# A change to a kernel

A Trainium2 kernel in Tile. Each change is traced through the code before it is run; then its result is given, and at the end why.

## The inputs

From the reference program:

~~~python
D_MODEL = 1024
BATCH = 1
SEQ = 512
DEPTH = 2
GRID_W = 64
CTX_LEN = 256
HEAD_DIM = 64
N_Q_HEADS = 8
N_KV_HEADS = 2
ATTN_WIDTH = N_Q_HEADS * HEAD_DIM
KV_WIDTH = 2 * N_KV_HEADS * HEAD_DIM
CONV_CH = D_MODEL - ATTN_WIDTH
CONF_K = 31
ROPE_AXIS_DIM = HEAD_DIM // 2
ROPE_THETA = 10000.0
Q_BLOCK = 128
EVEN_IN = ATTN_WIDTH + KV_WIDTH + 2 * CONV_CH
SC_K = 3
N_EXPERTS = 16
EC_CAPACITY = 2
EXPERT_FF = 1024
N_MOD = 6
EPS = 1e-6
N_EVEN = (DEPTH + 1) // 2
N_ODD = DEPTH // 2
kernel_name = "hybrid_attn_conformer_shortconv_ec_moe_dit"
_drawn_inputs = setup_inputs
def setup_inputs(seed: int = 0) -> dict:
    key = jax.random.key(seed)
    ks = iter(jax.random.split(key, 32))
    def nrm(shape, s):
        return jax.random.normal(next(ks), shape, jnp.float32) * s
    def gain(shape):
        return 1.0 + nrm(shape, 0.1)
    L, D, E, F = DEPTH, D_MODEL, N_EXPERTS, EXPERT_FF
    return {
        "x": nrm((BATCH, SEQ, D), 1.0),
        "c": nrm((BATCH, D), 1.0),
        "ctx": nrm((BATCH, CTX_LEN, D), 1.0),
        "c_ctx": nrm((D,), 1.0),
        "ada_w": nrm((L, D, N_MOD * D), 0.5 * D ** -0.5),
        "ada_b": nrm((L, N_MOD * D), 0.1),
        "norm1_g": gain((L, D)),
        "norm2_g": gain((L, D)),
        "ev_w_in": nrm((N_EVEN, D, EVEN_IN), D ** -0.5),
        "ev_q_g": gain((N_EVEN, HEAD_DIM)),
        "ev_k_g": gain((N_EVEN, HEAD_DIM)),
        "ev_conv_w": nrm((N_EVEN, CONF_K, CONV_CH), CONF_K ** -0.5),
        "ev_conv_b": nrm((N_EVEN, CONV_CH), 0.02),
        "ev_ln_g": gain((N_EVEN, CONV_CH)),
        "ev_ln_b": nrm((N_EVEN, CONV_CH), 0.02),
        "ev_w_out": nrm((N_EVEN, ATTN_WIDTH + CONV_CH, D), (ATTN_WIDTH + CONV_CH) ** -0.5),
        "sc_w_in": nrm((N_ODD, D, 3 * D), D ** -0.5),
        "sc_conv_w": nrm((N_ODD, SC_K, D), SC_K ** -0.5),
        "sc_w_out": nrm((N_ODD, D, D), D ** -0.5),
        "moe_w_r": nrm((L, D, E), D ** -0.5),
        "moe_w_gate": nrm((L, E, D, F), D ** -0.5),
        "moe_w_up": nrm((L, E, D, F), D ** -0.5),
        "moe_w_down": nrm((L, E, F, D), F ** -0.5),
        "final_g": gain((D,)),
    }
def setup_inputs(seed=0):
    import zlib
    import numpy as np
    out = dict(_drawn_inputs(seed))
    spreads = {}
    factors = {'ctx': 5.438,
     'ev_q_g': 8.0,
     'ev_k_g': 8.0,
     'ev_conv_b': 8.0,
     'ev_ln_g': 2.944,
     'ev_ln_b': 8.0}
    for name, (base, spread) in spreads.items():
        noise = np.random.default_rng([zlib.crc32(name.encode()), seed]).standard_normal(out[name].shape)
        drawn = base * np.exp(spread * noise) if base else spread * noise
        out[name] = jnp.asarray(drawn.astype(out[name].dtype))
    for name, factor in factors.items():
        out[name] = (out[name] * factor).astype(out[name].dtype)
    return out
~~~

## The kernel

This version passes the check below.

~~~python
from contextlib import ExitStack
import concourse.bass as bass
import concourse.tile as tile
from concourse import mybir
from concourse.masks import make_identity
from concourse._compat import with_exitstack
F32 = mybir.dt.float32
F32R = mybir.dt.float32r
I32 = mybir.dt.int32
U32 = mybir.dt.uint32
AF = mybir.ActivationFunctionType
OP = mybir.AluOpType
AX = mybir.AxisListType
D = 1024
S = 512
KD = D // 128
NT = S // 128
NCTX = 2
NE = 16
EPS = 1e-6
TAPS = 31
PADW = 544
@with_exitstack
def backbone(ctx, tc, x, c, cx, c_ctx, ada_w, ada_b, norm1_g, norm2_g, ev_w_in, ev_q_g, ev_k_g,
             ev_conv_w, ev_conv_b, ev_ln_g, ev_ln_b, ev_w_out, sc_w_in, sc_conv_w, sc_w_out,
             moe_w_r, moe_w_gate, moe_w_up, moe_w_down, final_g, rope_cos, rope_sin, out):
    nc = tc.nc
    pe, act, dve, pool = nc.tensor, nc.scalar, nc.vector, nc.gpsimd
    ctx.enter_context(tc.manual_schedule())
    keep = ctx.enter_context(tc.tile_pool(name="keep", bufs=1))
    ringp = ctx.enter_context(tc.tile_pool(name="ringp", bufs=4))
    bigp = ctx.enter_context(tc.tile_pool(name="bigp", bufs=9))
    wp = ctx.enter_context(tc.tile_pool(name="wp", bufs=3))
    tp = ctx.enter_context(tc.tile_pool(name="tp", bufs=11))
    pp = ctx.enter_context(tc.tile_pool(name="pp", bufs=5))
    sp = ctx.enter_context(tc.tile_pool(name="sp", bufs=4))
    psum = ctx.enter_context(tc.tile_pool(name="psum", bufs=1, space=bass.MemoryType.PSUM))
    cnt = [0]
    def nm(p):
        cnt[0] += 1
        return f"{p}{cnt[0]}"
    def T(shape, dt=F32):
        return tp.tile(shape, dt, tag="t", name=nm("t"))
    def BIG(shape, dt=F32):
        return bigp.tile(shape, dt, tag="big", name=nm("big"))
    def W(shape, dt=F32):
        return wp.tile(shape, dt, tag="w", name=nm("w"))
    def P3(shape, dt=F32):
        return pp.tile(shape, dt, tag="p", name=nm("p"))
    def C4(shape, dt=F32):
        return tp.tile(shape, dt, tag="t", name=nm("t"))
    def RING(shape):
        return ringp.tile(shape, F32, tag="ring", name=nm("ring"))
    slots = [0]
    def SLOT(shape):
        slots[0] += 1
        i = (slots[0] - 1) % 14
        return RING(shape) if i < 4 else W(shape) if i < 7 else BIG(shape)
    def PA(shape):
        return psum.tile(shape, F32, tag="pa", name=nm("pa"), bufs=2)
    def PB(shape):
        return psum.tile(shape, F32, tag="pb", name=nm("pb"), bufs=4)
    def SM(shape, dt=F32, tag="sm", bufs=24):
        return sp.tile(shape, dt, tag=tag, name=nm("sm"), bufs=bufs)
    def K(shape, name, dt=F32):
        return keep.tile(shape, dt, tag=name, name=name)
    def bcast_rows(src, n):
        return bass.AP(tensor=src.tensor, offset=src.offset, ap=[[0, 128], [1, n]])
    hall = K([128, NT, D], "hall")
    h = [hall[:, t] for t in range(NT)]
    for t in range(NT):
        nc.sync.dma_start(h[t], x[0, t * 128:(t + 1) * 128, :])
    va = T([128, 128])
    act.dma_start(va[0:96], ada_b.rearrange("l (j p) -> (l j) p", p=128))
    act.dma_start(va[96:112], norm1_g.rearrange("l (j p) -> (l j) p", p=128))
    act.dma_start(va[112:128], norm2_g.rearrange("l (j p) -> (l j) p", p=128))
    vb = T([128, 128])
    act.dma_start(vb[36:44], c.rearrange("l (j p) -> (l j) p", p=128))
    act.dma_start(vb[44:52], c_ctx.rearrange("(j p) -> j p", p=128))
    act.dma_start(vb[0:4], ev_conv_b.rearrange("l (j p) -> (l j) p", p=128))
    act.dma_start(vb[4:8], ev_ln_g.rearrange("l (j p) -> (l j) p", p=128))
    act.dma_start(vb[8:12], ev_ln_b.rearrange("l (j p) -> (l j) p", p=128))
    act.dma_start(vb[12:36], sc_conv_w.rearrange("l k (j p) -> (l k j) p", p=128))
    vc = T([128, 128])
    act.dma_start(vc[0:124], ev_conv_w.rearrange("l k (j p) -> (l k j) p", p=128))
    qkg = K([128, 128], "qkg")
    pool.dma_start(qkg[:, 0:64], bcast_rows(ev_q_g, 64))
    pool.dma_start(qkg[:, 64:128], bcast_rows(ev_k_g, 64))
    cst = K([128, 2, NT, 32], "cst")
    pool.dma_start(cst[:, 0], rope_cos.rearrange("(t p) f -> p t f", p=128))
    pool.dma_start(cst[:, 1], rope_sin.rearrange("(t p) f -> p t f", p=128))
    wr = K([128, 2, KD, NE], "wr")
    for l in range(2):
        pool.dma_start(wr[:, l], moe_w_r[l].rearrange("(k p) e -> p k e", p=128))
    wra = K([128, KD, 32], "wra")
    pool.memset(wra, 0.0)
    ident = K([128, 128], "ident")
    make_identity(nc, ident)
    ones = K([128, 128], "ones")
    dve.memset(ones, 1.0)
    G5 = K([128, D], "G5")
    iota = K([128, S], "iota")
    pool.iota(iota, pattern=[[1, S]], base=0, channel_multiplier=0, allow_small_or_imprecise_dtypes=True)
    def vec_T(src, n, name):
        p = PB([128, 128])
        pe.transpose(p[:, 0:n], src[0:n, :], ident[0:n, 0:n])
        dst = K([128, n], name)
        dve.tensor_copy(dst, p[:, 0:n])
        return dst
    vbT = vec_T(vb, 52, "vbT")
    vaT = vec_T(va, 128, "vaT")
    vcT = vec_T(vc, 124, "vcT")
    csil = K([128, KD, 32], "csil")
    dve.memset(csil, 0.0)
    act.activation(csil[:, :, 0], vbT[:, 36:44], AF.Silu)
    act.activation(csil[:, :, 1], vbT[:, 44:52], AF.Silu)
    mT = [[K([128, 48], f"mT{l}{b}") for b in range(2)] for l in range(2)]
    def ada_finish(l, r, ps):
        st = T([128, 4, 128])
        act.copy(st, ps.rearrange("p (a b) -> p a b", b=128))
        pt = PB([128, 4, 4, 32])
        for cb in range(4):
            pe.transpose(pt[:, cb], st[:, cb, :], ident)
        for b in range(2 if l == 0 and r == 0 else 1):
            dve.tensor_tensor(
                mT[l][b][:, r * 16:(r + 1) * 16].rearrange("p (g a) -> p a g", a=4),
                pt[:, :, :, b],
                vaT[:, l * 48 + r * 16:l * 48 + (r + 1) * 16].rearrange("p (g a) -> p a g", a=4),
                op=OP.add)
    def ada_chunk(l, r, k):
        w = RING([128, 2048])
        nc.sync.dma_start(w, ada_w[l, k * 128:(k + 1) * 128, r * 2048:(r + 1) * 2048])
        return w
    def ada_vec_steps(l, rounds):
        for r in rounds:
            acc = [C4([128, 512]) for _ in range(4)]
            for k in range(KD):
                w = ada_chunk(l, r, k)
                for g in range(4):
                    wg = w[:, g * 512:(g + 1) * 512]
                    if k == 0:
                        dve.tensor_scalar(acc[g], wg, csil[:, k, 0:1], None, op0=OP.mult)
                    else:
                        dve.scalar_tensor_tensor(acc[g], wg, csil[:, k, 0:1], acc[g], op0=OP.mult, op1=OP.add)
                yield
            yield
            ps = PB([128, 512])
            for g in range(4):
                pe.matmul(ps[32 * g:32 * g + 32, :], ones[:, 0:32], acc[g], start=True, stop=True,
                          tile_position=(0, 32 * g))
            ada_finish(l, r, ps)
    def ada_steps(jobs, ahead):
        ws = {}
        ps = None
        for i, (l, r, k) in enumerate(jobs):
            for n in range(i, min(i + ahead + 1, len(jobs))):
                if n not in ws:
                    ws[n] = ada_chunk(*jobs[n])
            w = ws.pop(i)
            if k == 0:
                ps = PB([128, 512])
            for g in range(4):
                pe.matmul(ps[32 * g:32 * g + 32, :], csil[:, k, :], w[:, g * 512:(g + 1) * 512],
                          start=(k == 0), stop=(k == KD - 1), tile_position=(0, 32 * g))
            if k == KD - 1:
                ada_finish(l, r, ps)
            yield
    def mod_scale(l, b, g0, s0, name):
        a = K([128, KD], name)
        dve.scalar_tensor_tensor(a, mT[l][b][:, s0 * 8:s0 * 8 + 8], 1.0, vaT[:, g0:g0 + 8],
                                 op0=OP.add, op1=OP.mult)
        return a
    def row_bcast(col, dst):
        for half in range(2):
            p = PB([128, 4, 128])
            for j in range(4):
                dg = T([128, 128])
                dve.tensor_scalar(dg, ident, col[:, half * 4 + j:half * 4 + j + 1], None, op0=OP.mult)
                pe.matmul(p[:, j], ones, dg, start=True, stop=True)
            act.copy(dst[half], p.rearrange("p a b -> p (a b)"))
    def gate_rows(l):
        G2 = [C4([128, 512]) for _ in range(2)]
        row_bcast(mT[l][0][:, 16:24], G2)
        return G2
    def router_setup(l):
        a2 = mod_scale(l, 0, 112 + l * 8, 4, f"a2_{l}")
        sh2 = mT[l][0][:, 24:32]
        for k in range(KD):
            pool.tensor_scalar(wra[:, k, 0:NE], wr[:, l, k], a2[:, k:k + 1], None, op0=OP.mult)
        pc = PB([128, NE])
        for k in range(KD):
            pe.matmul(pc, sh2[:, k:k + 1].to_broadcast([128, 128]), wr[:, l, k], start=(k == 0), stop=(k == KD - 1))
        cb = SM([128, NE])
        dve.tensor_copy(cb, pc)
        return a2, sh2, cb
    def newton(v, ss, inv, n):
        dve.tensor_scalar(v, ss, inv, EPS, op0=OP.mult, op1=OP.add)
        ii = SM([128, n], I32, tag=f"nt{n}", bufs=4)
        dve.tensor_scalar(ii, v.bitcast(I32), 1, None, op0=OP.logical_shift_right)
        y = SM([128, n], tag=f"nt{n}", bufs=4)
        dve.tensor_scalar(y.bitcast(I32), ii, -1.0, float(0x5F3759DF), op0=OP.mult, op1=OP.add)
        dve.tensor_scalar(v, v, -0.5, None, op0=OP.mult)
        t = SM([128, n], tag=f"nt{n}", bufs=4)
        for _ in range(3):
            dve.tensor_tensor(t, y, y, op=OP.mult)
            dve.tensor_tensor(t, t, v, op=OP.mult)
            dve.scalar_tensor_tensor(y, t, 1.5, y, op0=OP.add, op1=OP.mult)
        return y
    def rms_rstd(tiles):
        n = len(tiles)
        ss = SM([128, n])
        for i, a in enumerate(tiles):
            junk = PA([128, D])
            act.activation(junk, a, AF.Square, accum_out=ss[:, i:i + 1])
        v = SM([128, n], tag=f"nt{n}", bufs=4)
        return newton(v, ss, 1.0 / D, n)
    def normalise(tiles, dst):
        rstd = rms_rstd(tiles)
        for i, a in enumerate(tiles):
            dve.tensor_scalar(dst[i], a, rstd[:, i:i + 1], None, op0=OP.mult)
    def split(hi, lo, src):
        act.copy(hi, src)
        pool.tensor_tensor(lo, src, hi.bitcast(F32), op=OP.subtract)
    def norm_T(xr, n, a, sh, hi, lo, hook=None, ks=range(KD), lag=2):
        w = n * 128
        for k in ks:
            p = PB([128, w])
            for t in range(n):
                pe.transpose(p[:, t * 128:(t + 1) * 128], xr[t][:, k * 128:(k + 1) * 128], ident)
            f = T([128, w])
            act.activation(f, p, AF.Identity, scale=a[:, k:k + 1], bias=sh[:, k:k + 1])
            dve.tensor_copy(hi(k), f)
            (pool if k % 2 else dve).tensor_tensor(lo(k), f, hi(k).bitcast(F32), op=OP.subtract)
            if hook and k >= lag:
                hook(k - lag)
        if hook:
            for k in range(KD - lag, KD):
                hook(k)
    def mm3(o, terms, first=True, last=True):
        n = len(terms)
        for i, (ah, al, bh, bl) in enumerate(terms):
            pe.matmul(o, ah, bh, start=first and i == 0, stop=False)
            pe.matmul(o, ah, bl, start=False, stop=False)
            pe.matmul(o, al, bh, start=False, stop=last and i == n - 1)
    def load_piece(src, c0, slot=None):
        w = (slot or RING)([128, KD, 256])
        nc.sync.dma_start(w, src[:, c0:c0 + 256].rearrange("(k p) n -> p k n", p=128))
        return w
    def split_cols(w, j):
        hl = W([128, 2, KD, 128], F32R)
        split(hl[:, 0], hl[:, 1], w[:, :, j * 128:(j + 1) * 128])
        return hl[:, 0], hl[:, 1]
    def split_rows(w, kh):
        hl = W([128, 2, 4, 256], F32R)
        split(hl[:, 0], hl[:, 1], w[:, kh * 4:(kh + 1) * 4, :])
        return hl[:, 0], hl[:, 1]
    def run_units(units, ahead=2, done=None):
        done = done or {}
        for i in range(min(ahead, len(units))):
            if i not in done:
                done[i] = units[i][0]()
        for i, (_, run) in enumerate(units):
            if i + ahead < len(units):
                done[i + ahead] = units[i + ahead][0]()
            run(done.pop(i))
    def chan_mm(p, w, Hh, Hl, mid=None):
        for kh in range(2):
            mm3(p, [(w[0][:, k], w[1][:, k], Hh[k], Hl[k]) for k in range(kh * 4, kh * 4 + 4)],
                first=(kh == 0), last=(kh == 1))
            if kh == 0 and mid:
                mid()
    def tok_mm(p, w, kh, Zh, Zl, n, mid=None):
        for t in range(n):
            ts_ = slice(t * 128, (t + 1) * 128)
            mm3(p[:, t], [(Zh[kh * 4 + k][:, ts_], Zl[kh * 4 + k][:, ts_], w[0][:, k], w[1][:, k])
                          for k in range(4)], first=(kh == 0 and t % 2 == 0), last=(kh == 1 and t % 2 == 1))
    xr = [BIG([128, 2, D]) for _ in range(2)]
    xr1 = [xr[t // 2][:, t % 2] for t in range(NT)]
    normalise(h, xr1)
    for _ in ada_steps([(0, 0, k) for k in range(KD)], 0):
        pass
    adas = ada_steps([(0, r, k) for r in (1, 2) for k in range(KD)] + [(1, 0, k) for k in range(KD)], 2)
    def fill(n):
        for _ in range(n):
            next(adas, None)
    a1 = mod_scale(0, 0, 96, 1, "a1_0")
    ac = mod_scale(0, 1, 96, 1, "ac_0")
    win = ev_w_in[0]
    pu0 = load_piece(win, 768, BIG)
    pg0 = load_piece(win, 1280, BIG)
    hc = BIG([128, 2, D])
    nc.sync.dma_start(hc, cx[0].rearrange("(t p) d -> p t d", p=128))
    hch = [hc[:, t] for t in range(NCTX)]
    hnh = [BIG([128, 4, S], F32R) for _ in range(2)]
    hnl = [BIG([128, 4, S], F32R) for _ in range(2)]
    Hh = [hnh[k // 4][:, k % 4] for k in range(KD)]
    Hl = [hnl[k // 4][:, k % 4] for k in range(KD)]
    raws = {"u0": pu0, "g0": pg0}
    first = {}
    def first_mm(p, w):
        def f(k):
            mm3(p, [(w[0][:, k], w[1][:, k], Hh[k], Hl[k])], first=(k == 0), last=(k == KD - 1))
        return f
    first[0] = split_cols(raws["u0"], 0)
    first_p = PB([128, S])
    norm_T(xr1, NT, a1, mT[0][0][:, 0:8], lambda k: Hh[k], lambda k: Hl[k], first_mm(first_p, first[0]))
    gpads = [None] * 4
    accs = [None] * 4
    def conv_steps():
        for j in range(4):
            while gpads[j] is None:
                yield
            pair = [C4([128, S]), C4([128, S])]
            gp = gpads[j]
            accs[j] = pair[0]
            dve.tensor_scalar(pair[0], gp[:, 0:S], vcT[:, j:j + 1], vbT[:, j:j + 1], op0=OP.mult, op1=OP.add)
            dve.tensor_scalar(pair[1], gp[:, 1:1 + S], vcT[:, 4 + j:5 + j], None, op0=OP.mult)
            yield
            for k in range(2, TAPS):
                acc = pair[k % 2]
                dve.scalar_tensor_tensor(acc, gp[:, k:k + S], vcT[:, k * 4 + j:k * 4 + j + 1], acc,
                                         op0=OP.mult, op1=OP.add)
                yield
            dve.tensor_tensor(pair[0], pair[0], pair[1], op=OP.add)
            yield
    conv = conv_steps()
    def taps(n):
        for _ in range(n):
            next(conv, None)
    qt = BIG([128, NT, 512])
    kvt = BIG([128, NT + NCTX, 256])
    ck = {}
    def need(name, c0):
        def f():
            raws[name] = load_piece(win, c0)
        return f
    def glu_units(j):
        def run_u(w):
            if j == 0:
                ck["u"] = first_p
                return
            ck["u"] = PB([128, S])
            chan_mm(ck["u"], w, Hh, Hl)
        def run_g(w):
            psg = PB([128, S])
            chan_mm(psg, w, Hh, Hl)
            sg = T([128, S])
            act.activation(sg, psg, AF.Sigmoid)
            gp = gpads[j] = C4([128, PADW])
            pool.memset(gp[:, 0:15], 0.0)
            pool.memset(gp[:, 15 + S:PADW], 0.0)
            dve.tensor_tensor(gp[:, 15:15 + S], ck["u"], sg, op=OP.mult)
        return [(lambda: split_cols(raws[f"u{j // 2}"], j % 2), run_u),
                (lambda: split_cols(raws[f"g{j // 2}"], j % 2), run_g)]
    def ctx_prep():
        xc = BIG([128, 2, D])
        xc1 = [xc[:, t] for t in range(NCTX)]
        normalise(hch, xc1)
        ck["h"] = BIG([128, KD, 256], F32R)
        ck["l"] = BIG([128, KD, 256], F32R)
        def flip_ctx(k):
            norm_T(xc1, NCTX, ac, mT[0][1][:, 0:8], lambda k: ck["h"][:, k], lambda k: ck["l"][:, k], ks=[k])
        return [lambda k=k: flip_ctx(k) for k in range(KD)]
    def kv_unit(kh):
        def run(w):
            if kh == 0:
                ck["p"] = PA([128, NT, 256])
                ck["c"] = PA([128, NCTX, 256])
            tok_mm(ck["p"], w, kh, Hh, Hl, NT)
            tok_mm(ck["c"], w, kh, [ck["h"][:, k] for k in range(KD)], [ck["l"][:, k] for k in range(KD)], NCTX)
            if kh == 1:
                act.copy(kvt[:, 0:NT], ck["p"])
                act.copy(kvt[:, NT:NT + NCTX], ck["c"])
        return (lambda: split_rows(raws["kv"], kh), run)
    def q_unit(i, kh):
        def run(w):
            if kh == 0:
                ck["p"] = PA([128, NT, 256])
            tok_mm(ck["p"], w, kh, Hh, Hl, NT)
            if kh == 1:
                act.copy(qt[:, :, i * 256:(i + 1) * 256], ck["p"])
        return (lambda: split_rows(raws[f"q{i}"], kh), run)
    rs = {}
    def head_rstd(tag, srcs, nhead):
        n = len(srcs) * nhead
        ss = SM([128, n], tag=f"ss{tag}", bufs=1)
        for t, a in enumerate(srcs):
            sq = T([128, nhead, 64])
            act.activation(sq, a.rearrange("p (a b) -> p a b", b=64), AF.Square)
            dve.tensor_reduce(ss[:, t * nhead:(t + 1) * nhead], sq, axis=AX.X, op=OP.add)
        vv = SM([128, n], tag=f"nt{tag}", bufs=1)
        rs[tag] = SM([128, n], tag=f"rs{tag}", bufs=1)
        dve.tensor_copy(rs[tag], newton(vv, ss, 1.0 / 64, n))
    def k_stats():
        head_rstd("k", [kvt[:, t, 0:128] for t in range(NT + NCTX)], 2)
    def q_stats(half):
        head_rstd(f"q{half}", [qt[:, t, half * 256:(half + 1) * 256] for t in range(NT)], 4)
    tabs = []
    def rope_tables():
        for i in range(2):
            tb = G5[:, i * 512:(i + 1) * 512].rearrange("p (a b c) -> p a b c", a=4, b=NT)
            g1 = qkg[:, i * 64:i * 64 + 32]
            g2 = qkg[:, i * 64 + 32:i * 64 + 64]
            for n_, (cs, g) in enumerate(((0, g1), (1, g2), (0, g2), (1, g1))):
                pool.tensor_tensor(tb[:, n_], cst[:, cs], g[:, None, :].to_broadcast([128, NT, 32]), op=OP.mult)
            tabs.append(tb)
    def rope(x1, x2, tb, u, d1, d2):
        pool.tensor_tensor(u[0], x1, tb[0], op=OP.mult)
        pool.tensor_tensor(u[1], x2, tb[1], op=OP.mult)
        pool.tensor_tensor(u[2], x2, tb[2], op=OP.mult)
        pool.tensor_tensor(u[3], x1, tb[3], op=OP.mult)
        pool.tensor_tensor(d1, u[0], u[1], op=OP.subtract)
        pool.tensor_tensor(d2, u[2], u[3], op=OP.add)
    KA = BIG([128, 2, (NT + NCTX) * 128], F32R)
    KB = BIG([128, 2, (NT + NCTX) * 128], F32R)
    dve.tensor_copy(KB[64:96], ones[64:96, 0:1][:, :, None].to_broadcast([32, 2, (NT + NCTX) * 128]))
    QT = [BIG([128, 4, S], F32R) for _ in range(2)]
    NK = NT + NCTX
    def k_prep():
        kn = P3([128, NK, 2, 64])
        dve.tensor_tensor(kn, kvt[:, :, 0:128].rearrange("p t (a b) -> p t a b", b=64),
                          rs["k"].rearrange("p (t a) -> p t a", a=2)[:, :, :, None].to_broadcast([128, NK, 2, 64]),
                          op=OP.mult)
        kr = P3([128, NK, 2, 64])
        dve.tensor_tensor(kr[:, NT:].rearrange("p t a b -> p (t a) b"), kn[:, NT:].rearrange("p t a b -> p (t a) b"),
                          qkg[:, 64:128][:, None, :].to_broadcast([128, 2 * NCTX, 64]), op=OP.mult)
        for a in range(2):
            u = T([128, 4, NT, 32])
            rope(kn[:, 0:NT, a, 0:32], kn[:, 0:NT, a, 32:64], [tabs[1][:, i] for i in range(4)],
                 [u[:, i] for i in range(4)], kr[:, 0:NT, a, 0:32], kr[:, 0:NT, a, 32:64])
        def halves_k(t):
            k2 = T([128, 2, 2, 2, 64], F32R)
            src = kr[:, t][:, :, None, :].to_broadcast([128, 2, 2, 64])
            dve.tensor_copy(k2[:, :, 0], src)
            dve.tensor_tensor(k2[:, :, 1], src, k2[:, :, 0].bitcast(F32), op=OP.subtract)
            return lambda: flip_k(t, k2)
        def flip_k(t, k2):
            p = PB([128, 2, 2, 128])
            for kv in range(2):
                for i in range(2):
                    pe.transpose(p[:, kv, i], k2[:, kv, i].bitcast(F32).rearrange("p a b -> p (a b)"), ident)
            act.copy(KA[:, :, t * 128:(t + 1) * 128], p[:, :, 0])
            act.copy(KB[0:64, :, t * 128:(t + 1) * 128], p[0:64, :, 1])
        return [lambda t=t: halves_k(t) for t in range(NK)]
    def q_prep(t, half):
        hs = slice(half * 4, half * 4 + 4)
        qq = P3([128, 2, 4, 64])
        qn, qr = qq[:, 0], qq[:, 1]
        dve.tensor_tensor(qn, qt[:, t].rearrange("p (a b) -> p a b", b=64)[:, hs],
                          rs[f"q{half}"][:, t * 4:t * 4 + 4][:, :, None].to_broadcast([128, 4, 64]), op=OP.mult)
        u = T([128, 4, 4, 32])
        rope(qn[:, :, 0:32], qn[:, :, 32:64], [tabs[0][:, i, t][:, None, :].to_broadcast([128, 4, 32]) for i in range(4)],
             [u[:, i] for i in range(4)], qr[:, :, 0:32], qr[:, :, 32:64])
        def halves_q():
            q2 = T([128, 4, 2, 64], F32R)
            dve.tensor_copy(q2[:, :, 0], qr)
            dve.tensor_tensor(q2[:, :, 1], qr, q2[:, :, 0].bitcast(F32), op=OP.subtract)
            return lambda: flip_q(q2)
        def flip_q(q2):
            p = PB([128, 4, 128])
            for i in range(4):
                pe.transpose(p[:, i], q2[:, i].bitcast(F32).rearrange("p a b -> p (a b)"), ident)
            act.copy(QT[half][:, :, t * 128:(t + 1) * 128], p)
        return halves_q
    units = (glu_units(0) + glu_units(1) + [kv_unit(0), kv_unit(1), q_unit(0, 0), q_unit(0, 1)] + glu_units(2)
             + [q_unit(1, 0), q_unit(1, 1)] + glu_units(3))
    later = []
    def advance(limit=None):
        todo = later[:limit]
        del later[:len(todo)]
        new = []
        for f in todo:
            g = f()
            if g:
                new += g if isinstance(g, list) else [g]
        later.extend(new)
    hooks = {0: [need("kv", 512), ctx_prep], 1: [need("q0", 0), rope_tables], 3: [need("u1", 1024)],
             4: [need("g1", 1536)], 5: [k_stats, k_prep], 6: [need("q1", 256)],
             7: [lambda: q_stats(0), lambda: q_prep(0, 0), lambda: q_prep(1, 0)],
             8: [lambda: q_prep(2, 0), lambda: q_prep(3, 0)],
             11: [lambda: q_stats(1)], 12: [lambda: q_prep(0, 1), lambda: q_prep(1, 1)]}
    def wrap(i, u):
        def run(w):
            fill(1)
            u[1](w)
            advance(4)
            for f in hooks.get(i, []):
                g = f()
                if g:
                    later.extend(g if isinstance(g, list) else [g])
            taps(9 if i < 12 else 5)
        return (u[0], run)
    run_units([wrap(i, u) for i, u in enumerate(units)], done=first)
    mh = BIG([128, 4, S], F32R)
    ml = BIG([128, 4, S], F32R)
    gh = BIG([128, 4, S], F32R)
    gl = BIG([128, 4, S], F32R)
    def ln_steps():
        pm = PB([128, S])
        for j in range(4):
            pe.matmul(pm, ones, accs[j], start=(j == 0), stop=(j == 3))
        yield
        pv = None
        for j in range(4):
            dve.scalar_tensor_tensor(accs[j], pm, -1.0 / S, accs[j], op0=OP.mult, op1=OP.add)
            if j % 2:
                yield
        pv = PB([128, NT])
        for j in range(4):
            sq = T([128, S])
            act.activation(sq, accs[j], AF.Square)
            for t in range(NT):
                pe.matmul(pv[:, t:t + 1], sq[:, t * 128:(t + 1) * 128], ones[:, 0:1], start=(j == 0 and t == 0),
                          stop=(j == 3 and t == 3))
            yield
        rstd = newton(SM([128, NT], tag="nt4", bufs=4), pv, 1.0 / S, NT)
        yield
        yy = PB([128, S])
        for t in range(NT):
            dg = T([128, 128])
            dve.tensor_scalar(dg, ident, rstd[:, t:t + 1], None, op0=OP.mult)
            pe.matmul(yy[:, t * 128:(t + 1) * 128], ones, dg, start=True, stop=True)
        yield
        for j in range(4):
            dve.tensor_tensor(accs[j], accs[j], yy, op=OP.mult)
            yield
        yield "tail"
        for j in range(4):
            act.activation(accs[j], accs[j], AF.Silu, scale=vbT[:, 4 + j:5 + j], bias=vbT[:, 8 + j:9 + j])
            act.copy(gh[:, j], accs[j])
            dve.tensor_tensor(gl[:, j], accs[j], gh[:, j].bitcast(F32), op=OP.subtract)
    ln = ln_steps()
    NP = 4
    mm = [K([128, NT, 32], f"mm{i}") for i in range(2)]
    for m_ in mm:
        pool.memset(m_, 0.0)
    msk = K([128, 2], "msk")
    pool.memset(msk, 0.0)
    pool.memset(msk[64:68, 1:2], 1.0)
    pool.memset(msk[64:66, 1:2], 0.0)
    pool.memset(msk[64:66, 0:1], 1.0)
    mx, sb, qb, pts, pos, acc = {}, {}, {}, {}, {}, {}
    def score(pr, n_, t):
        hh = 2 * pr + n_
        g = hh // 4
        ts_ = slice(t * 128, (t + 1) * 128)
        if n_ == 0 and t == 0:
            mx[pr] = SM([128, 2, 2, NT], bufs=2, tag="mx")
        if t == 0:
            qb[hh] = T([128, S], F32R)
            pool.tensor_copy(qb[hh][0:64], QT[g][0:64, hh % 4].bitcast(F32))
        def mm2(o, ks_):
            pe.matmul(o, QT[g][:, hh % 4, ts_], KA[:, g, ks_], start=True, stop=False)
            pe.matmul(o, QT[g][0:64, hh % 4, ts_], KB[0:64, g, ks_], start=False, stop=True)
        sa = PB([128, S])
        mm2(sa, slice(0, S))
        dve.tensor_reduce(mx[pr][:, n_, 0, t:t + 1], sa, axis=AX.X, op=OP.max)
        if t % 2 == 0:
            sb[hh] = PB([128, 2, 256])
        mm2(sb[hh][:, t % 2], slice(S, NK * 128))
        if t % 2:
            dve.tensor_reduce(mx[pr][:, n_, 1, t - 1:t + 1], sb[hh], axis=AX.X, op=OP.max)
    def max_rows(pr):
        m_ = mm[pr % 2]
        v = mx[pr]
        dve.tensor_tensor(v[:, :, 0], v[:, :, 0], v[:, :, 1], op=OP.max)
        hi = m_[:, :, 0:4].rearrange("p t (n w) -> p n w t", w=2)
        dve.tensor_scalar(hi[:, :, 0].bitcast(F32R), v[:, :, 0], -1.0, None, op0=OP.mult)
        dve.scalar_tensor_tensor(hi[:, :, 1].bitcast(F32R), v[:, :, 0], -1.0, hi[:, :, 0], op0=OP.mult,
                                 op1=OP.subtract)
        p = PB([128, S])
        for t in range(NT):
            pe.matmul(p[64:96, t * 128:(t + 1) * 128], m_[:, t], ident, start=True, stop=True, tile_position=(0, 64))
        for n_ in range(2):
            act.activation(qb[2 * pr + n_][64:96], p[64:96], AF.Copy, scale=msk[64:96, n_:n_ + 1])
    def score_T(pr, kt):
        g = pr // 2
        ks_ = slice(kt * 128, (kt + 1) * 128)
        p = PA([128, 2, S])
        for n_ in range(2):
            hh = 2 * pr + n_
            pe.matmul(p[:, n_], KA[:, g, ks_], QT[g][:, hh % 4], start=True, stop=False)
            pe.matmul(p[:, n_], KB[0:96, g, ks_], qb[hh][0:96], start=False, stop=True)
        pts[pr, kt] = P3([128, 2, S])
        act.activation(pts[pr, kt], p, AF.Exp, scale=0.125)
    def apply_v(pr, kt):
        g = pr // 2
        if kt == 0:
            pos[pr] = PB([128, S])
            acc[pr] = P3([128, 2, S])
        po = pos[pr]
        pt = pts[pr, kt]
        for n_ in range(2):
            pe.matmul(po[64 * n_:64 * n_ + 64], kvt[:, kt, 128 + g * 64:192 + g * 64], pt[:, n_],
                      start=(kt == 0), stop=(kt == NK - 1), tile_position=(0, 64 * n_))
        if kt:
            pool.tensor_tensor(acc[pr], pts[pr, 0] if kt == 1 else acc[pr], pt, op=OP.add)
    def attn_out(pr):
        rr = PB([128, S])
        for n_ in range(2):
            pe.matmul(rr[64 * n_:64 * n_ + 64], ones[:, 0:64], acc[pr][:, n_], start=True, stop=True,
                      tile_position=(0, 64 * n_))
        rb = T([128, S])
        dve.reciprocal(rb, rr)
        o = T([128, S])
        dve.tensor_tensor(o, pos[pr], rb, op=OP.mult)
        act.copy(mh[:, pr], o)
        dve.tensor_tensor(ml[:, pr], o, mh[:, pr].bitcast(F32), op=OP.subtract)
    NM = NP * NK
    wout = {}
    plan = {}
    def at(m, f, *args):
        plan.setdefault(m, []).append((f, args))
    for pr in range(NP):
        for i, o_ in enumerate((-8, -7, -7, -6, -5, -5, -4, -3)):
            at(pr * NK + o_, score, pr, i // 4, i % 4)
        at(pr * NK - 2, max_rows, pr)
        at(pr * NK + NK + 1, attn_out, pr)
    def woven(m):
        advance(2)
        if m < 11:
            taps(2)
            fill(1)
        if m == 11:
            taps(124)
        if m >= 11 and "tail" not in wout:
            if next(ln) == "tail":
                wout["tail"] = True
        if m == 15:
            wout["G2"] = gate_rows(0)
        if m == 16:
            wout["r"] = router_setup(0)
        if m == 18:
            wout[0] = load_piece(ev_w_out[0], 0)
            wout[1] = load_piece(ev_w_out[0], 256)
            wout["s"] = {n_: split_rows(wout[n_], 0) for n_ in range(2)}
    for m in range(-8, NM + 2):
        if -1 <= m < NM - 1:
            score_T((m + 1) // NK, (m + 1) % NK)
        for f, args in plan.get(m, ()):
            f(*args)
        if m in (-4, -2):
            later.append(q_prep(m // 2 + 4, 1))
        if m < 0:
            advance(1)
        elif m < NM:
            apply_v(m // NK, m % NK)
            woven(m)
    fill(48)
    for _ in ln:
        pass
    def out_proj(l, wout, zh, zl, ow, G2, before=(), done=None):
        ssp = SM([128, 4, NT], tag="ssp", bufs=1)
        pa = {}
        ps = {}
        def unit(i, kh):
            def prep():
                if i not in ow:
                    ow[i] = load_piece(wout, i * 256)
                return split_rows(ow[i], kh)
            def run(w):
                cs = slice(i * 256, (i + 1) * 256)
                if kh == 0:
                    pa[i] = PA([128, NT, 256])
                tok_mm(pa[i], w, kh, zh, zl, NT)
                for f, j in after.get((i, kh), ()):
                    f(j)
                if kh == 0:
                    return
                o = [T([128, 2, 256]) for _ in range(2)]
                for th in range(2):
                    dve.tensor_tensor(o[th], pa[i][:, 2 * th:2 * th + 2],
                                      G2()[i // 2][:, (i % 2) * 256:(i % 2) * 256 + 256][:, None, :].to_broadcast([128, 2, 256]), op=OP.mult)
                    dve.tensor_tensor(hall[:, 2 * th:2 * th + 2, cs], hall[:, 2 * th:2 * th + 2, cs], o[th],
                                      op=OP.add)
                    for t in (2 * th, 2 * th + 1):
                        act.activation(o[th][:, t % 2], h[t][:, cs], AF.Square, accum_out=ssp[:, i, t:t + 1])
            return prep, run
        hT = {}
        def logits_flip(i):
            for k in (2 * i, 2 * i + 1):
                p = PB([128, S])
                for t in range(NT):
                    pe.transpose(p[:, t * 128:(t + 1) * 128], h[t][:, k * 128:(k + 1) * 128], ident)
                hT[k] = T([128, S])
                (act.copy if k % 2 else dve.tensor_copy)(hT[k], p)
        def logits_mm(i):
            if i == 0:
                ps["l"] = PB([128, 128])
            pl = ps["l"]
            for k in (2 * i, 2 * i + 1):
                for t in range(NT):
                    pe.matmul(pl[32 * t:32 * t + 32, :], wra[:, k], hT[k][:, t * 128:(t + 1) * 128],
                              start=(k == 0), stop=(k == KD - 1), tile_position=(0, 32 * t))
        after = {(1, 1): [(logits_flip, 0)], (2, 0): [(logits_mm, 0), (logits_flip, 1)], (3, 0): [(logits_mm, 1)],
                 (3, 1): [(logits_flip, 2)]}
        run_units(list(before) + [unit(i, kh) for i0 in (0, 2) for kh in range(2) for i in (i0, i0 + 1)], done=done)
        logits_mm(2)
        logits_flip(3)
        logits_mm(3)
        return ssp, ps["l"]
    zh = [mh[:, k] for k in range(4)] + [gh[:, k] for k in range(4)]
    zl = [ml[:, k] for k in range(4)] + [gl[:, k] for k in range(4)]
    route0 = out_proj(0, ev_w_out[0], zh, zl, {0: wout[0], 1: wout[1]}, lambda: wout["G2"],
                      done=wout["s"])
    def moe(l, setup, route):
        a2, sh2, cb = setup
        ssp, pl = route
        lg = T([128, 128])
        act.copy(lg, pl)
        pt = PB([128, NT, 32])
        pe.transpose(pt.rearrange("p a b -> p (a b)"), lg, ident)
        ss = SM([128, NT])
        dve.tensor_reduce(ss, ssp.rearrange("p a b -> p b a"), axis=AX.X, op=OP.add)
        rstd = newton(SM([128, NT], tag="nt4", bufs=4), ss, 1.0 / D, NT)
        lt = SM([128, NT, NE], tag="af", bufs=2)
        dve.tensor_tensor(lt, pt[:, :, 0:NE], rstd[:, :, None].to_broadcast([128, NT, NE]), op=OP.mult)
        dve.tensor_tensor(lt, lt, cb[:, None, :].to_broadcast([128, NT, NE]), op=OP.add)
        mx = SM([128, NT])
        dve.tensor_reduce(mx, lt, axis=AX.X, op=OP.max)
        af = SM([128, NT, NE], tag="af", bufs=2)
        dve.tensor_tensor(af, lt, mx[:, :, None].to_broadcast([128, NT, NE]), op=OP.subtract)
        act.activation(af, af, AF.Exp)
        sm = SM([128, NT])
        dve.tensor_reduce(sm, af, axis=AX.X, op=OP.add)
        rc = SM([128, NT])
        dve.reciprocal(rc, sm)
        dve.tensor_tensor(af, af, rc[:, :, None].to_broadcast([128, NT, NE]), op=OP.mult)
        pq = PB([128, S])
        for t in range(NT):
            pe.transpose(pq[0:NE, t * 128:(t + 1) * 128], af[:, t], ident)
        work = [T([128, S]) for _ in range(2)]
        dve.tensor_copy(work[0][0:NE], pq[0:NE])
        xr = [BIG([128, 2, D]) for _ in range(2)]
        xr2 = [xr[t // 2][:, t % 2] for t in range(NT)]
        for t in range(NT):
            act.activation(xr2[t], h[t], AF.Copy, scale=rstd[:, t:t + 1])
        gd = SM([128, 128], tag="gd", bufs=2)
        ix = SM([128, 64], U32, tag="ix", bufs=1)
        idd = SM([128, 128], tag="gd", bufs=2)
        for r in range(8):
            g8 = gd[0:NE, r * 8:(r + 1) * 8]
            src, dst = work[r % 2][0:NE], work[1 - r % 2][0:NE]
            dve.max(out=g8, in_=src)
            if r < 7:
                dve.match_replace(out=dst, in_to_replace=g8, in_values=src, imm_value=-1.0)
            dve.max_index(out=ix[0:NE, r * 8:(r + 1) * 8], in_max=g8, in_values=src)
        dve.tensor_copy(gd[0:NE, 64:128], gd[0:NE, 0:64])
        dve.tensor_copy(idd[0:NE, 0:64], ix[0:NE])
        dve.tensor_copy(idd[0:NE, 64:128], ix[0:NE])
        pg = PB([128, 2, NE])
        pe.transpose(pg[:, 0], gd[0:NE], ident[0:NE, 0:NE])
        pe.transpose(pg[:, 1], idd[0:NE], ident[0:NE, 0:NE])
        gateT = SM([128, NE], tag="gateT", bufs=1)
        dve.tensor_copy(gateT, pg[:, 0])
        isel = SM([128, NE // 2], tag="isel", bufs=1)
        pgi = pg[:, 1].rearrange("p (a b) -> p a b", b=2)
        dve.tensor_copy(isel[0:64], pgi[0:64, :, 0])
        dve.tensor_copy(isel[64:128], pgi[64:128, :, 1])
        def gather(pair):
            C = P3([128, S])
            dve.tensor_scalar(C, iota, isel[:, pair:pair + 1], None, op0=OP.is_equal)
            pp_ = PB([128, NT, 128])
            for t in range(NT):
                pe.transpose(pp_[:, t], C[:, t * 128:(t + 1) * 128], ident)
            Pm = T([128, NT, 128])
            act.copy(Pm, pp_)
            pa = PA([128, KD, 128])
            xs = [C4([128, 4, 128]) for _ in range(2)]
            def part(ks):
                for k in ks:
                    for t in range(NT):
                        pe.matmul(pa[:, k], xr2[t][:, k * 128:(k + 1) * 128], Pm[:, t],
                                  start=(t == 0), stop=(t == NT - 1))
                for k in ks:
                    dve.tensor_scalar(xs[k // 4][:, k % 4], pa[:, k], a2[:, k:k + 1], sh2[:, k:k + 1],
                                      op0=OP.mult, op1=OP.add)
            return C, xs, part
        def scatter(C, ys):
            for t in range(NT):
                for dh in range(2):
                    ds = slice(dh * 512, (dh + 1) * 512)
                    p = PB([128, 512])
                    pe.matmul(p, C[:, t * 128:(t + 1) * 128], ys[dh], start=True, stop=True)
                    dve.tensor_tensor(h[t][:, ds], h[t][:, ds], p, op=OP.add)
        def chunks(src, e):
            for kk in range(0, KD, 2):
                w = SLOT([128, 2, D])
                nc.sync.dma_start(w, src[l, e, kk * 128:(kk + 2) * 128, :].rearrange("(k p) n -> p k n", p=128))
                for k in (kk, kk + 1):
                    yield k, w[:, k - kk]
        def halves(ps, lhs, w, k):
            for f in range(2):
                pe.matmul(ps[64 * f:64 * f + 64, :], lhs, w[:, f * 512:(f + 1) * 512], start=(k == 0),
                          stop=(k == KD - 1), tile_position=(0, 64 * f))
        cur = gather(0)
        cur[2](range(0, 2))
        cur[2](range(2, 4))
        prev = None
        for pair in range(NE // 2):
            C, xs, part = cur
            ys = [T([128, 512]) for _ in range(2)]
            for par in range(2):
                e = pair * 2 + par
                ps_ = slice(par * 64, par * 64 + 64)
                pgu = []
                for src in (moe_w_gate, moe_w_up):
                    ps = PB([128, 512])
                    for k, w in chunks(src, e):
                        if e == 0 and src is moe_w_gate and k in (2, 4):
                            part(range(k + 2, k + 4))
                        halves(ps, xs[k // 4][:, k % 4, ps_], w, k)
                    pgu.append(ps)
                sl = T([128, 512])
                act.activation(sl, pgu[0], AF.Silu)
                hid = T([128, 4, 128])
                dve.tensor_tensor(hid, sl.rearrange("p (a b) -> p a b", b=128),
                                  pgu[1].rearrange("p (a b) -> p a b", b=128), op=OP.mult)
                if e == 0:
                    row_bcast(mT[l][0][:, 40:48], [G5[:, 0:512], G5[:, 512:1024]])
                if par == 0 and prev is not None:
                    scatter(*prev)
                if par == 1 and pair + 1 < NE // 2:
                    cur = gather(pair + 1)
                    cur[2](range(KD))
                ph = PB([128, 4, 128])
                for j in range(4):
                    pe.transpose(ph[:, j], hid[:, j], ident)
                hT = P3([128, 4, 128])
                act.copy(hT, ph)
                po = PB([128, 512])
                for k, w in chunks(moe_w_down, e):
                    halves(po, hT[:, k % 4, (k // 4) * 64:(k // 4) * 64 + 64], w, k)
                for dh in range(2):
                    hs = slice(64 * dh, 64 * dh + 64)
                    ds = slice(dh * 512, (dh + 1) * 512)
                    dve.scalar_tensor_tensor(ys[dh][ps_], po[hs], gateT[hs, e:e + 1],
                                             G5[hs, ds], op0=OP.mult, op1=OP.mult)
            prev = (C, ys)
        scatter(*prev)
    moe(0, wout["r"], route0)
    praw = {}
    for i in range(3):
        praw[i] = load_piece(sc_w_in[0], (D, 2 * D, 0)[i], BIG)
    a1 = mod_scale(1, 0, 104, 1, "a1_1")
    xr = [BIG([128, 2, D]) for _ in range(2)]
    xr1 = [xr[t // 2][:, t % 2] for t in range(NT)]
    first = {0: split_cols(praw[0], 0)}
    normalise(h, xr1)
    hnh = [BIG([128, 4, S], F32R) for _ in range(2)]
    hnl = [BIG([128, 4, S], F32R) for _ in range(2)]
    Hh = [hnh[k // 4][:, k % 4] for k in range(KD)]
    Hl = [hnl[k // 4][:, k % 4] for k in range(KD)]
    first_p = PB([128, S])
    norm_T(xr1, NT, a1, mT[1][0][:, 0:8], lambda k: Hh[k], lambda k: Hl[k], first_mm(first_p, first[0]))
    zhb = [None] * 2
    zlb = [None] * 2
    ada1 = ada_vec_steps(1, range(1, 3))
    cur = {}
    class Z:
        def __init__(self, buf):
            self.buf = buf
        def __getitem__(self, k):
            return self.buf[k // 4][:, k % 4]
    zh, zl = Z(zhb), Z(zlb)
    def sc_unit(j, i):
        def prep():
            if j % 2 == 0 and j:
                praw[i] = load_piece(sc_w_in[0], (D, 2 * D, 0)[i] + (j // 2) * 256)
            return split_cols(praw[i], j % 2)
        def run(w):
            if j or i:
                p = PB([128, S])
                chan_mm(p, w, Hh, Hl)
            else:
                p = first_p
            next(ada1, None)
            if i == 0:
                cur["c"] = T([128, S])
                act.copy(cur["c"], p)
            elif i == 1:
                gp = C4([128, PADW])
                pool.memset(gp[:, 0:1], 0.0)
                pool.memset(gp[:, 1 + S:2 + S], 0.0)
                dve.tensor_tensor(gp[:, 1:1 + S], cur["c"], p, op=OP.mult)
                y = cur["y"] = T([128, S])
                dve.tensor_scalar(y, gp[:, 0:S], vbT[:, 12 + j:13 + j], None, op0=OP.mult)
                for k in (1, 2):
                    dve.scalar_tensor_tensor(y, gp[:, k:k + S], vbT[:, 12 + k * 8 + j:13 + k * 8 + j], y,
                                             op0=OP.mult, op1=OP.add)
            else:
                if j % 4 == 0:
                    zhb[j // 4] = BIG([128, 4, S], F32R)
                    zlb[j // 4] = BIG([128, 4, S], F32R)
                y = cur["y"]
                dve.tensor_tensor(y, y, p, op=OP.mult)
                act.copy(zh[j], y)
                dve.tensor_tensor(zl[j], y, zh[j].bitcast(F32), op=OP.subtract)
            if (j, i) == (6, 2):
                for _ in ada1:
                    pass
                cur["G2"] = gate_rows(1)
                cur["r"] = router_setup(1)
        return prep, run
    route1 = out_proj(1, sc_w_out[0], zh, zl, {}, lambda: cur["G2"],
                      before=[sc_unit(j, i) for j in range(KD) for i in range(3)], done=first)
    moe(1, cur["r"], route1)
    fg = BIG([128, D])
    pool.dma_start(fg, bcast_rows(final_g, D))
    rstd = rms_rstd(h)
    for t in range(NT):
        o = BIG([128, D])
        dve.scalar_tensor_tensor(o, h[t], rstd[:, t:t + 1], fg, op0=OP.mult, op1=OP.mult)
        nc.sync.dma_start(out[0, t * 128:(t + 1) * 128, :], o)
_INS = ['x', 'c', 'ctx', 'c_ctx', 'ada_w', 'ada_b', 'norm1_g', 'norm2_g', 'ev_w_in', 'ev_q_g', 'ev_k_g',
        'ev_conv_w', 'ev_conv_b', 'ev_ln_g', 'ev_ln_b', 'ev_w_out', 'sc_w_in', 'sc_conv_w', 'sc_w_out',
        'moe_w_r', 'moe_w_gate', 'moe_w_up', 'moe_w_down', 'final_g', 'rope_cos', 'rope_sin']
_OUTS = [((1, 512, 1024), 'float32')]
def _rope_tables():
    import numpy as _np
    f = _np.float32
    pos = _np.arange(S)
    row, col = (pos // 64).astype(f), (pos % 64).astype(f)
    inv = _np.power(f(10000.0), -_np.arange(0, 32, 2).astype(f) / f(32)).astype(f)
    ang = _np.concatenate([row[:, None] * inv, col[:, None] * inv], axis=-1).astype(f)
    return _np.cos(ang).astype(f), _np.sin(ang).astype(f)
def kernel(**inputs):
    import numpy as _np
    import concourse.bacc as _bacc
    import concourse.tile as _tile
    from concourse import mybir as _mybir
    from concourse.bass_utils import run_bass_kernel_spmd as _run
    inputs = dict(inputs)
    inputs['rope_cos'], inputs['rope_sin'] = _rope_tables()
    nc = _bacc.Bacc("TRN2", target_bir_lowering=False, num_devices=1)
    arrays, args = {}, []
    for name in _INS:
        a = _np.ascontiguousarray(inputs[name])
        arrays[f"in_{name}_dram"] = a
        args.append(nc.dram_tensor(f"in_{name}_dram", a.shape, _mybir.dt.from_np(a.dtype), kind="ExternalInput").ap())
    for i, (shape, dtype) in enumerate(_OUTS):
        dt = _mybir.dt.from_np(_np.dtype(dtype))
        args.append(nc.dram_tensor(f"out_{i}_dram", shape, dt, kind="ExternalOutput").ap())
    with _tile.TileContext(nc) as tc:
        backbone(tc, *args)
    r = _run(nc, [arrays], core_ids=[0])
    got = tuple(r.results[0][f"out_{i}_dram"] for i in range(len(_OUTS)))
    return got[0]
~~~

## The check

Each version is built for the chip and then run in the instruction-level simulator with its race detector on. The run must end, and the outputs must be finite and agree with the reference within bounds. A version can fail by a data race, a semaphore race, a deadlock, NaN or inf, wrong values, a read of memory that it has not written, or a refusal by the build. The simulator fills memory that was never written with NaN and refuses most reads of bytes that still belong to an earlier tile. Tile gives a tile its slot at its first write; tiles of one tag take their slots in the order in which the code first writes them, while other ready work may be reordered; a deadlock over slots is found when the kernel is built.

## Change 1, to the kernel above

~~~diff
--- before.py
+++ after.py
@@ -546,9 +546,6 @@
         ts_ = slice(t * 128, (t + 1) * 128)
         if n_ == 0 and t == 0:
             mx[pr] = SM([128, 2, 2, NT], bufs=2, tag="mx")
-        if t == 0:
-            qb[hh] = T([128, S], F32R)
-            pool.tensor_copy(qb[hh][0:64], QT[g][0:64, hh % 4].bitcast(F32))
         def mm2(o, ks_):
             pe.matmul(o, QT[g][:, hh % 4, ts_], KA[:, g, ks_], start=True, stop=False)
             pe.matmul(o, QT[g][0:64, hh % 4, ts_], KB[0:64, g, ks_], start=False, stop=True)
@@ -572,7 +569,10 @@
         for t in range(NT):
             pe.matmul(p[64:96, t * 128:(t + 1) * 128], m_[:, t], ident, start=True, stop=True, tile_position=(0, 64))
         for n_ in range(2):
-            act.activation(qb[2 * pr + n_][64:96], p[64:96], AF.Copy, scale=msk[64:96, n_:n_ + 1])
+            hh = 2 * pr + n_
+            qb[hh] = T([128, S], F32R)
+            act.copy(qb[hh][0:64], QT[hh // 4][0:64, hh % 4].bitcast(F32))
+            act.activation(qb[hh][64:96], p[64:96], AF.Copy, scale=msk[64:96, n_:n_ + 1])
     def score_T(pr, kt):
         g = pr // 2
         ks_ = slice(kt * 128, (kt + 1) * 128)
@@ -595,15 +595,27 @@
                       start=(kt == 0), stop=(kt == NK - 1), tile_position=(0, 64 * n_))
         if kt:
             pool.tensor_tensor(acc[pr], pts[pr, 0] if kt == 1 else acc[pr], pt, op=OP.add)
+        if kt == NK - 1:
+            pos[pr] = T([128, S])
+            act.copy(pos[pr], po)
+    rws = {}
+    def attn_sums(pr):
+        sums = PB([128, NT, 2])
+        for t in range(NT):
+            for n_ in range(2):
+                pe.matmul(sums[:, t, n_:n_ + 1], acc[pr][:, n_, t * 128:(t + 1) * 128], ones[:, 0:1], start=True,
+                          stop=True)
+        rinv = SM([128, NT, 2], tag="rinv", bufs=2)
+        dve.reciprocal(rinv, sums)
+        rws[pr] = T([128, NT, 2, 64])
+        act.copy(rws[pr], rinv[:, :, :, None].to_broadcast([128, NT, 2, 64]))
     def attn_out(pr):
         rr = PB([128, S])
-        for n_ in range(2):
-            pe.matmul(rr[64 * n_:64 * n_ + 64], ones[:, 0:64], acc[pr][:, n_], start=True, stop=True,
-                      tile_position=(0, 64 * n_))
-        rb = T([128, S])
-        dve.reciprocal(rb, rr)
+        for t in range(NT):
+            pe.matmul(rr[:, t * 128:(t + 1) * 128], rws[pr][:, t].rearrange("p a b -> p (a b)"), ident, start=True,
+                      stop=True)
         o = T([128, S])
-        dve.tensor_tensor(o, pos[pr], rb, op=OP.mult)
+        dve.tensor_tensor(o, pos[pr], rr, op=OP.mult)
         act.copy(mh[:, pr], o)
         dve.tensor_tensor(ml[:, pr], o, mh[:, pr].bitcast(F32), op=OP.subtract)
     NM = NP * NK
@@ -615,7 +627,8 @@
         for i, o_ in enumerate((-8, -7, -7, -6, -5, -5, -4, -3)):
             at(pr * NK + o_, score, pr, i // 4, i % 4)
         at(pr * NK - 2, max_rows, pr)
-        at(pr * NK + NK + 1, attn_out, pr)
+        at(pr * NK + NK + 1, attn_sums, pr)
+        at(pr * NK + NK + 2, attn_out, pr)
     def woven(m):
         advance(2)
         if m < 11:
@@ -634,7 +647,7 @@
             wout[0] = load_piece(ev_w_out[0], 0)
             wout[1] = load_piece(ev_w_out[0], 256)
             wout["s"] = {n_: split_rows(wout[n_], 0) for n_ in range(2)}
-    for m in range(-8, NM + 2):
+    for m in range(-8, NM + 3):
         if -1 <= m < NM - 1:
             score_T((m + 1) // NK, (m + 1) % NK)
         for f, args in plan.get(m, ()):
~~~

### Trace

**1. The diff, hunk by hunk.**
- `score`: drops the `qb[hh]` tile (tag "t") and its Pool copy.
- `max_rows`: makes `qb[hh]` (tag "t"), writes partitions 0:64 with `act.copy`, then 64:96 as before.
- `apply_v`: at `kt == NK - 1`, copies the PSUM accumulator into a new "t" tile under `pos[pr]`.
- `attn_sums` (new): `sums` (tag "pb"), `rinv` (new tag, 2 bufs), `rws[pr]` (tag "t", 2048 B).
- `attn_out`: `rr` comes from four matmuls of `rws` against `ident`; `rb` is gone.
- Plan: `attn_sums` at offset NK+1, `attn_out` at NK+2.
- Loop end: NM+2 becomes NM+3.

**2. Does every planned call run, and in order?** NK=6 and NM=24. `attn_sums` falls at m=7, 13, 19, 25 and `attn_out` at 8, 14, 20, 26. `range(-8, 27)` reaches 26. At m=26, `score_T` is barred by `m < NM - 1` and `apply_v` by `elif m < NM`. All four heads-pairs reach `mh` and `ml` before `out_proj`.

**3. Is `qb` written before it is read?** `max_rows(pr)` runs at 6pr-2, that is -2, 4, 10, 16. The first reader, `score_T(pr, 0)`, runs at 6pr-1. It reads `qb[hh][0:96]`, and 0:64 plus 64:96 cover exactly that; partitions 96:128 are not read. The source `QT[hh // 4]` is the same tile as the old `QT[g]`. Its half 1 needs `flip_q` for t=0..3: two flips run at m=-8 and -7, the next at -3, the last at -1, while head 4 is first copied at m=10. The copy is SBUF to SBUF on ScalarE, with an F32R output as in `act.copy(gh[:, j], accs[j])`. No name is stale: `score` no longer mentions `qb`.

**4. Is `pos[pr]` the right object at each read?** `po = pos[pr]` is taken before the rebinding. At kt=0..4 the dictionary holds the PSUM tile; at kt=5 (m=6pr+5) both matmuls with `stop=(kt == NK - 1)` precede `act.copy(pos[pr], po)`. Both halves, partitions 0:64 and 64:128, are written. `attn_out` three trips later reads the SBUF copy.

**5. The new arithmetic.** `acc[pr]` is [128 keys, 2, 512]. As the stationary operand, `acc[pr][:, n_, t*128:...]` is 128x128 against `ones[:, 0:1]`, so `sums[q, t, n]` is the key sum for query t*128+q. That is the old denominator. Each matmul has `start=True` on its own column. The Trainium skill's PSUM page says this clears bits over the bank, not data, so the earlier seven columns survive; none is accumulated onto. All eight columns are written before `dve.reciprocal`.
`rws[q, t, n, d]` is 1/sum for every d. The matmul with `ident` moving gives `rr[(n d), t*128+j] = rws[j, t, n, d]`. Partition 64n+d is head n, matching `po[64 * n_:64 * n_ + 64]`. All operands are plain F32. Four slices of 128 columns fill one bank. The final product takes one SBUF and one PSUM input, which is legal; the old form also had one PSUM operand after `rb` was evacuated.

**6. Do tag "t" slots (11) suffice?** Long holders first. The taps run 124 steps, 31 per channel block. Units 1 to 7 finish j=0 and j=1; unit 9 starts j=2, ended in unit 12; unit 13 does 5 steps of j=3. Trips m=0..10 add 22, so until m=11 the live set is three finished `accs`, the j=3 pair and `gpads[3]`: 6 tiles.
- m=-2: 6, `qb` 2, and one of `u`/`q2` at a time after their last use, at most 10.
- m=4: `score_T(0, 5)` is issued before `max_rows(1)`, so old `qb` tiles can retire; even together the count is 10.
- m=5: 6 + 2 + `pos` = 9.
- m=7: 6 + 2 + `pos` + `rws` = 10; a `st` from `ada_finish` would make 11.
- m=8: 6 + 2 + `pos` + `rws` + `o` = 11. Full, not over. No later first write precedes `o`'s last reader in this function.
- m=11: 6 + 2 + `pos[1]` = 9, then `taps(124)` leaves four `accs`.
- m=15: 4 + 2 + G2 2 + one `dg` or more, all transient.
- m=19: 4 + 2 + 2 + `pos` + `rws` = 10, and `yy`'s `dg` makes 11; each `dg` is freed by its own matmul.
- m=20: 10 + `o` = 11.
- m=26: 4 + 2 + 3 = 9.
The worst demand equals the 11 buffers, and every waiting write has its releaser earlier in the code.

**7. Do the four "pb" banks suffice?** The accumulator now frees at m=6pr+5 rather than at +7. At m=7: `pos[1]`, the ada bank, `sums` = 3. At m=8: `pos[1]`, ada, `rr` = 3; then `score(2)` adds `sa` and `sb` after `rr` is done, 4. At m=13: `pos[2]`, `pm`, `sums` = 3. At m=14: `pos[2]` and `rr`, then `pos[2]`, `sa`, `sb`, then `pv`. At m=19: `pos[3]` and `sums`, then `yy`. At m=20: `pos[3]`, `yy`, `rr`. The pressure falls. Each tile has its own bank, so ScalarE evacuating `po` meets PE only in other banks.

**8. Other pools.** `acc[pr]` in tag "p" has its last read at 6pr+7, the same trip as the old read. `mh` is first written at m=8 instead of 7, with no "big" first write between. `rinv` bufs=2 serves one pair at a time.

**9. Space.** Keep: about 31360 B. Pools: 32768 + 73728 + 24576 + 11*2176 + 20480 = 175488. Small pool: about 4896, now +64. Total about 211808 against about 212,800 (about 208 KiB). `rws` is 2048 B, under the 2176 slot. The margin is about 1 KB; 64 bytes do not exhaust it.

**10. Removed waits.** The Pool copy took its QT dependency with it; the ScalarE copy reads the same tile and carries its own. The score reductions and `mx` are untouched.

**11. Weighing.** No fault was found. The riskiest access is `o` at m=8, when the "t" tag is exactly full; it closes because `qb` tiles are now made only in `max_rows`, after `score_T(pr - 1, 5)`. The transposing of the reciprocals through `ident` is the second risk and its indices match. The forecast is a pass.

Verdict before the run: it passes the check (chance of passing: 90 in 100).

### Result

The version passed the check.

## Why change 1 passed

A near version deadlocked:

~~~text
DeadlockException: Deadlock detected!
Tile t319_1957 (needed by I-1958, InstTensorTensor from kernel.py::618) is waiting for a slot of tag 't' of pool 'tp' (bufs=11); all of that tag's slots are held by t115_698, t186_1212, t216_1500, t219_1510, t220_1511, t248_1633, t268_1714, t289_1818, t298_1862, t311_1918, t91_475.
Tile pb321_1965 (needed by I-1966, InstMatmult from kernel.py::553) is waiting for a slot of tag 'pb' of pool 'psum' (bufs=4); all of that tag's slots are held by pb280_1770, pb303_1886, pb318_1952, pb320_1961.
[cut]
~~~

From that version to this one:

~~~diff
--- before.py
+++ after.py
@@ -547,7 +547,4 @@
         if n_ == 0 and t == 0:
             mx[pr] = SM([128, 2, 2, NT], bufs=2, tag="mx")
-        if t == 0:
-            qb[hh] = T([128, S], F32R)
-            act.copy(qb[hh][0:64], QT[g][0:64, hh % 4].bitcast(F32))
         def mm2(o, ks_):
             pe.matmul(o, QT[g][:, hh % 4, ts_], KA[:, g, ks_], start=True, stop=False)
@@ -573,5 +570,8 @@
             pe.matmul(p[64:96, t * 128:(t + 1) * 128], m_[:, t], ident, start=True, stop=True, tile_position=(0, 64))
         for n_ in range(2):
-            act.activation(qb[2 * pr + n_][64:96], p[64:96], AF.Copy, scale=msk[64:96, n_:n_ + 1])
+            hh = 2 * pr + n_
+            qb[hh] = T([128, S], F32R)
+            act.copy(qb[hh][0:64], QT[hh // 4][0:64, hh % 4].bitcast(F32))
+            act.activation(qb[hh][64:96], p[64:96], AF.Copy, scale=msk[64:96, n_:n_ + 1])
     def score_T(pr, kt):
         g = pr // 2
~~~

The tight place is tag "t" with `bufs=11` at m=8, where `attn_out(0)` first writes `o`. In the near version `score` made each `qb[hh]`, so `qb[4]` began at m=4 and `qb[5]` at m=7, while `qb[2]` and `qb[3]` were still wanted by `score_T(1, 5)` at m=10. Six more slots held three finished `accs`, the running tap pair and `gpads[3]`. With `pos[0]` that is 6 + 4 + 1 = 11, the number of holders in the message, and `o` is the twelfth.

The other half of the cycle likely runs so. `o` is the only way to free the bank of `rr`. The `score` call behind it finds the four "pb" banks held, likely by the ada sum, the PSUM accumulator of pair 1, `rr` and `sa`, so its next matmul waits. The reduction that would free `sa` stands behind the `o` instruction on VectorE, and the readers of `qb[2]` and `qb[3]` stand behind the matmul on TensorE.

This version makes `qb[hh] = T([128, S], F32R)` in `max_rows`, at 6pr-2. At m=8 only `qb[2]` and `qb[3]` live, so `o` makes 6 + 2 + 1 + 1 = 10. The rule, that a first write waits for a free slot of its tag, comes from the check and the message.

The trace in hindsight. The forecast was right. Step 6 decided it, by counting "t" slots trip by trip. It is false in "6 + 2 + `pos` + `rws` + `o` = 11. Full, not over": the last readers of `rws` are the `rr` matmuls, and `o` is computed from `rr`, so `rws` has gone and the count is 10. Its "m=20: 10 + `o` = 11" is likewise 10, and "m=26: 4 + 2 + 3 = 9" is 8. Step 11 repeats this in "when the "t" tag is exactly full"; one slot is spare. Step 11 names the right closing line, `qb` made only in `max_rows`. The pass settles the doubts over slots, banks, space and the transposed reciprocals for the check; on a chip the version was not run.

To carry over. When a change adds tiles to a full tag or moves where a long-lived tile is first written, count the tag's live tiles at each first write, from first write to last reader. Then follow what stands behind the waiting instruction on each engine's queue, including the PSUM banks it keeps held.
